# A change to a kernel

A Trainium2 kernel in Tile. Each change is traced through the code before it is run; then its result is given, and at the end why.

## The inputs

From the reference program:

~~~python
D_MODEL = 1024
BATCH = 1
SEQ = 256
DEPTH = 1
CHUNK = 64
SB_BLOCK = 128
SB_HEADS = 8
SB_HEAD_DIM = 64
SB_WIDTH = SB_HEADS * SB_HEAD_DIM
RET_HEADS = 8
RET_QK_DIM = 64
RET_V_DIM = 128
RET_QK_WIDTH = RET_HEADS * RET_QK_DIM
RET_V_WIDTH = RET_HEADS * RET_V_DIM
IN_COLS = 3 * SB_WIDTH + 2 * RET_QK_WIDTH + 2 * RET_V_WIDTH
N_BRANCHES = 2
ROPE_BASE = 10000.0
N_GROUPS = 4
EXPERTS_PER_GROUP = 4
N_EXPERTS = N_GROUPS * EXPERTS_PER_GROUP
TOP_K_IN_GROUP = 2
D_FF_EXPERT = 512
EPS = 1e-6
kernel_name = "hybrid_stickbreak_retention_hmoe"
_drawn_inputs = setup_inputs
def setup_inputs(seed: int = 0) -> dict:
    key = jax.random.key(seed)
    ks = jax.random.split(key, 20)
    f32 = jnp.float32
    def w(k, shape, fan_in):
        return jax.random.normal(k, shape, f32) * (fan_in ** -0.5)
    def gain(k, shape):
        return 1.0 + 0.02 * jax.random.normal(k, shape, f32)
    L = DEPTH
    return {
        "x": jax.random.normal(ks[0], (BATCH, SEQ, D_MODEL), f32),
        "norm_mix_g": gain(ks[1], (L, D_MODEL)),
        "w_in": w(ks[2], (L, D_MODEL, IN_COLS), D_MODEL),
        "w_gate": w(ks[3], (L, D_MODEL, N_BRANCHES * D_MODEL), D_MODEL),
        "b_gate": 0.02 * jax.random.normal(ks[4], (L, N_BRANCHES * D_MODEL), f32),
        "w_sb_out": w(ks[5], (L, SB_WIDTH, D_MODEL), SB_WIDTH),
        "w_ret_out": w(ks[6], (L, RET_V_WIDTH, D_MODEL), RET_V_WIDTH),
        "ret_norm_g": gain(ks[7], (L, RET_V_WIDTH)),
        "w_out": w(ks[8], (L, D_MODEL, D_MODEL), D_MODEL),
        "norm_ffn_g": gain(ks[9], (L, D_MODEL)),
        "w_group_router": w(ks[10], (L, D_MODEL, N_GROUPS), D_MODEL),
        "b_group_router": 0.01 * jax.random.normal(ks[11], (L, N_GROUPS), f32),
        "w_expert_router": w(ks[12], (L, D_MODEL, N_EXPERTS), D_MODEL),
        "b_expert_router": 0.01 * jax.random.normal(ks[13], (L, N_EXPERTS), f32),
        "w_exp_gate": w(ks[14], (L, N_EXPERTS, D_MODEL, D_FF_EXPERT), D_MODEL),
        "w_exp_up": w(ks[15], (L, N_EXPERTS, D_MODEL, D_FF_EXPERT), D_MODEL),
        "w_exp_down": w(ks[16], (L, N_EXPERTS, D_FF_EXPERT, D_MODEL), D_FF_EXPERT),
        "norm_final_g": gain(ks[17], (D_MODEL,)),
    }
def setup_inputs(seed=0):
    import zlib
    import numpy as np
    out = dict(_drawn_inputs(seed))
    spreads = {}
    factors = {'b_gate': 4.699,
     'ret_norm_g': 22.508,
     'b_group_router': 32.787,
     'b_expert_router': 28.134,
     'norm_final_g': 8.255,
     'norm_ffn_g': 7.38}
    for name, (base, spread) in spreads.items():
        noise = np.random.default_rng([zlib.crc32(name.encode()), seed]).standard_normal(out[name].shape)
        drawn = base * np.exp(spread * noise) if base else spread * noise
        out[name] = __import__('jax').numpy.asarray(drawn.astype(out[name].dtype))
    for name, factor in factors.items():
        out[name] = (out[name] * factor).astype(out[name].dtype)
    return out
~~~

## The kernel

This version passes the check below.

~~~python
from contextlib import ExitStack
import numpy as np
import concourse.bass as bass
import concourse.tile as tile
from concourse import mybir
from concourse._compat import with_exitstack
F32 = mybir.dt.float32
F32R = mybir.dt.float32r
BF16 = mybir.dt.bfloat16
I32 = mybir.dt.int32
AF = mybir.ActivationFunctionType
ALU = mybir.AluOpType
AX = mybir.AxisListType
P = 128
T = 256
D = 1024
KC = D // P
NB = T // P
NE = 16
CAP = 64
PLACE = 1024
EPS = 1e-6
SLOTS = 27
LIMIT = [
    (0, 19), (1, 22), (7, 23), (17, 24), (19, 25), (21, 26), (25, 27), (27, 28), (29, 29), (30, 32),
    (39, 33), (43, 34), (45, 40), (47, 41), (49, 42), (51, 43), (52, 46), (53, 47), (55, 48), (56, 49),
    (59, 50), (61, 51), (63, 52),
]
C_NU = 0
C_NO = 128
C_TRI = 256
C_COS = 384
C_SIN = 448
C_LT = 576
C_N = 592
def constants():
    c = np.zeros((P, C_N), np.float32)
    i = np.arange(P)
    c[:, C_NU:C_NU + P] = -(i[:, None] >= i[None, :]).astype(np.float32)
    c[:, C_NO:C_NO + P] = -1.0
    c[:, C_TRI:C_TRI + P] = (i[:, None] < i[None, :]) + PLACE * (i[:, None] == i[None, :])
    half = 32
    inv = np.float32(10000.0) ** (-np.arange(half, dtype=np.float32) / np.float32(half))
    ang = np.arange(T, dtype=np.float32)[:, None] * inv.astype(np.float32)[None, :]
    cos = np.cos(ang.astype(np.float64)).astype(np.float32).reshape(NB, P, half)
    sin = np.sin(ang.astype(np.float64)).astype(np.float32).reshape(NB, P, half)
    c[:, C_COS:C_COS + 64] = cos.transpose(1, 0, 2).reshape(P, 64)
    s2 = np.stack([-sin, sin], axis=2)
    c[:, C_SIN:C_SIN + 128] = s2.transpose(1, 0, 2, 3).reshape(P, 128)
    a = np.arange(4)
    c[:, C_LT:C_LT + 16] = np.where(a[None, :] < a[:, None], 0.0, np.finfo(np.float32).tiny).reshape(1, 16)
    lg = np.log(1.0 - 2.0 ** (-5.0 - np.arange(8.0)))
    s = np.arange(P)[:, None]
    t = np.arange(T)[None, :]
    keep = (s // 64) <= (t // 64)
    dist = np.where(keep, np.abs(t - s), 0)
    dec = np.where(keep[None], np.exp(lg[:, None, None] * dist[None]), 0.0) / 8.0
    dec = dec.transpose(1, 0, 2).reshape(P, 8 * T).astype(np.float32)
    return c, np.ascontiguousarray(dec)
R_MG = 0
R_BG = 8
R_RG = 24
R_FG = 32
R_BR = 40
R_WR = 60
R_GN = 220
R_FP = 228
R_N = 236
def pack(ins):
    w = np.concatenate([ins["w_group_router"][0], ins["w_expert_router"][0]], axis=1)
    b = np.concatenate([ins["b_group_router"][0], ins["b_expert_router"][0]])
    return np.ascontiguousarray(np.concatenate([
        ins["norm_mix_g"][0].reshape(KC, P).T,
        ins["b_gate"][0].reshape(16, P).T,
        ins["ret_norm_g"][0].reshape(8, P).T,
        ins["norm_ffn_g"][0].reshape(8, P).T,
        np.broadcast_to(b[None, :], (P, 20)),
        w.reshape(KC, P, 20).transpose(1, 0, 2).reshape(P, 160),
        ins["norm_final_g"].reshape(8, P).T,
        ins["norm_ffn_g"][0].reshape(4, P, 2).transpose(1, 0, 2).reshape(P, 8),
    ], axis=1))
@with_exitstack
def layer(ctx: ExitStack, tc, cst, dec, prm, x, w_in, w_gate, w_sb_out, w_ret_out,
          w_out, w_exp_gate, w_exp_up, w_exp_down, out):
    nc = tc.nc
    pe, act, dve, pool, sp = nc.tensor, nc.scalar, nc.vector, nc.gpsimd, nc.sync
    tt, stt = dve.tensor_tensor, dve.scalar_tensor_tensor
    PSUM = bass.MemoryType.PSUM
    big = ctx.enter_context(tc.tile_pool(name="big", bufs=1))
    sm = ctx.enter_context(tc.tile_pool(name="sm", bufs=1))
    pp = {"d": ctx.enter_context(tc.tile_pool(name="ps_d", bufs=4, space=PSUM)),
          "m": ctx.enter_context(tc.tile_pool(name="ps_m", bufs=2, space=PSUM))}
    pairs = ExitStack()
    pairs.__enter__()
    ps_z = pairs.enter_context(tc.tile_pool(name="ps_z", bufs=1, space=PSUM))
    ctx.enter_context(tc.manual_schedule())
    free = list(range(SLOTS))
    held = {}
    uid = [0]
    def take(shape=(P, 2048), dt=F32):
        s = free.pop(0)
        uid[0] += 1
        t = big.tile(list(shape), dt, name=f"b{uid[0]}", tag=f"s{s}")
        held[id(t)] = (s, t)
        return t
    def give(*ts):
        for t in ts:
            free.append(held.pop(id(t))[0])
    def small(shape, dt=F32, name=None, bufs=1, tag=None):
        uid[0] += 1
        return sm.tile(list(shape), dt, name=f"{name}_{uid[0]}", tag=tag or name, bufs=bufs)
    def bank(name="d", dt=F32):
        uid[0] += 1
        return pp[name].tile([P, 512 if dt == F32 else 1024], dt, name=f"p{uid[0]}", tag=name)
    def bank2():
        uid[0] += 1
        return ps_z.tile([P, 2, 512], F32, name=f"z{uid[0]}", tag="z")
    loads = []
    raws = {}
    limit, loaded = [0], [0]
    def cols(w, c0, n):
        return w[:, c0:c0 + n].rearrange("(kc p) n -> p kc n", p=P)
    def rows(w, r0, nk, c0, n):
        return w[r0:r0 + nk * P, c0:c0 + n].rearrange("(kc p) n -> p kc n", p=P)
    def plan(key, shape, parts, hook=None):
        loads.append((key, shape, parts, hook))
    def pump():
        while loads and loaded[0] < limit[0] and free:
            key, shape, parts, hook = loads.pop(0)
            t = raws[key] = take(shape)
            loaded[0] += 1
            for i, (at, src) in enumerate(parts):
                sp.dma_start(t[at], src)
                if hook:
                    hook(i)
    def along_k(src, pieces):
        n = src.shape[1] // pieces
        cuts = [slice(i * n, (i + 1) * n) for i in range(pieces)]
        return [((slice(None), c), src[:, c]) for c in cuts]
    def drop(key):
        give(raws.pop(key))
    par = small([P, R_N], F32, "par")
    act.dma_start(par, prm)
    xt = take([P, NB, D])
    cw = take([P, 2048])
    con = cw[:, 0:C_N]
    chunks = [(q, tb) for q in range(2) for tb in range(NB)]
    def load_x(i):
        q, tb = chunks[i]
        sp.dma_start(xt[:, tb, 512 * q:512 * q + 512], x[0, tb * P:(tb + 1) * P, 512 * q:512 * q + 512])
    load_x(0)
    load_x(1)
    ones = small([P, P], BF16, "ones")
    dve.memset(ones, 1.0)
    identr = small([P, P], F32R, "identr")
    ident = cw[:, 2048 - P:2048]
    pool.memset(ident, 1.0)
    pool.affine_select(ident, ident, pattern=[[1, P]], compare_op=ALU.is_equal, fill=0.0, base=0,
                       channel_multiplier=-1)
    dve.tensor_copy(identr, ident)
    ident = identr.bitcast(F32)
    mhalf = small([P, 4], F32, "mhalf")
    pool.memset(mhalf, -0.5)
    def keep_warm(n, name="m"):
        ps = bank(name)
        for _ in range(4 * n):
            pe.matmul(ps[:, 0:P], ones, ones, start=True, stop=True)
    units = []
    def dense_a(tag, w, c0, ncol, rhs, evac, nk=KC):
        width = 2048 // nk
        for r in range(ncol // width):
            key = (tag, r)
            plan(key, [P, nk, width], along_k(cols(w, c0 + r * width, width), 1))
            uw = width // 2
            for j in range(2):
                units.append(dict(key=key, sl=(slice(None), slice(j * uw, (j + 1) * uw)), last=j == 1,
                                  shape=(nk, uw), kind="a", x=rhs, evac=evac,
                                  chunk=(r * width + j * uw) // P))
    def dense_b(tag, w, c0, widths, lhs, evac, pieces=1, hook=None):
        at = 0
        for width in widths:
            nk = 2048 // width
            for r in range(KC // nk):
                key = (tag, at, r)
                plan(key, [P, nk, width], along_k(rows(w, r * nk * P, nk, c0 + at, width), pieces), hook)
                uk = nk // 2
                for j in range(2):
                    units.append(dict(key=key, sl=(slice(uk * j, uk * j + uk), slice(None)), last=j == 1,
                                      shape=(uk, width), kind="b", x=lhs, evac=evac,
                                      cols=slice(at, at + width), k0=r * nk + j * uk))
                pieces, hook = 1, None
            at += width
    xh = take([P, KC, T], F32R)
    xl = take([P, KC, T], F32R)
    X = (xh, xl)
    splits = [take([P, 2, 1024], F32R) for _ in range(3)]
    scr = cw[:, C_N + 704:C_N + 1216]
    split_done = [0]
    views = {}
    def split_parts(i):
        u = units[i]
        raw = raws[u["key"]][:, u["sl"][0], u["sl"][1]]
        hi, lo = [splits[i % 3][:, h, :].rearrange("p (a b) -> p a b", a=u["shape"][0]) for h in range(2)]
        views[i] = (hi, lo)
        act.activation(hi, raw, AF.Copy)
        yield
        tt(lo, raw, hi.bitcast(F32), op=ALU.subtract)
        if u["last"]:
            drop(u["key"])
        split_done[0] += 1
        pump()
        yield
    def split_to(n):
        while split_done[0] <= min(n, len(units) - 1):
            list(split_parts(split_done[0]))
    acc = [None]
    deferred = []
    def kth(x, k):
        return x[k // 4][:, k % 4, :] if isinstance(x, list) else x[:, k, :]
    def mm_unit(i):
        u = units[i]
        wh, wl = views.pop(i)
        h, l = u["x"]()
        nk, width = u["shape"]
        outs = []
        if u["kind"] == "a":
            for c in range(width // P):
                ps = bank()[:, 0:T]
                cs = slice(c * P, (c + 1) * P)
                for k in range(nk):
                    pe.matmul(ps, wh[:, k, cs], h[:, k, :], start=k == 0, stop=False)
                    pe.matmul(ps, wh[:, k, cs], l[:, k, :], start=False, stop=False)
                for k in range(nk):
                    pe.matmul(ps, wl[:, k, cs], h[:, k, :], start=False, stop=k == nk - 1)
                outs.append((u["chunk"] + c, ps))
        else:
            if u["k0"] == 0:
                acc[0] = [bank()[:, 0:width] for _ in range(NB)]
            ps = acc[0]
            for n, (a, b) in enumerate(((h, wh), (l, wh), (h, wl))):
                for j in range(nk):
                    k = u["k0"] + j
                    for tb in range(NB):
                        pe.matmul(ps[tb], kth(a, k)[:, tb * P:(tb + 1) * P], b[:, j, :],
                                  start=n == 0 and k == 0, stop=n == 2 and k == KC - 1)
            if u["k0"] + nk == KC:
                outs.append((u["cols"], ps))
        split_to(i + LA)
        run = deferred[:]
        deferred.clear()
        for f in run:
            f()
        for where, ps in outs:
            u["evac"](where, ps)
    A = {}
    def act_tile(name, shape, dt=F32):
        if name not in A:
            A[name] = take(shape, dt)
        return A[name]
    def rstd_of(ss, n, name):
        r = small(ss.shape, F32, name, bufs=2)
        pool.tensor_scalar(r, ss, 1.0 / n, EPS, op0=ALU.mult, op1=ALU.add)
        r2 = small(ss.shape, F32, name + "p", bufs=2)
        pool.tensor_tensor(r2, r, mhalf[:, 0:ss.shape[-1]], op=ALU.pow)
        return r2
    rx = [None]
    rb = cw[:, C_N + 192:C_N + 192 + 2 * T].rearrange("p (a t) -> p a t", a=2)
    csr = cw[:, C_N:C_N + 192].rearrange("p (b k f) -> p b k f", b=NB, k=3)
    def ev_qk(which):
        def f(c, ps):
            t = act_tile("sbqk", [P, 2, 4, T])
            tt(t[:, which, c, :], ps, rb[:, 1 - which, :], op=ALU.mult)
        return f
    def ev_tok(name, n, func=AF.Copy):
        def f(cs, ps):
            t = act_tile(name, [P, NB, n])
            for tb in range(NB):
                act.activation(t[:, tb, cs], ps[tb], func, scale=rx[0][:, tb:tb + 1])
        return f
    def ev_rot(which):
        def f(cs, ps):
            t = act_tile("rot", [P, 2, NB, 512])
            for tb in range(NB):
                s4 = ps[tb].rearrange("p (h b f) -> p h b f", h=8, b=2)
                d4 = t[:, which, tb, :].rearrange("p (h b f) -> p h b f", h=8, b=2)
                u = scr
                u4 = u.rearrange("p (h b f) -> p h b f", h=8, b=2)
                tt(d4, s4, csr[:, tb, 0:1, None, :].rearrange("p a b f -> p a b f").to_broadcast([P, 8, 2, 32]),
                   op=ALU.mult)
                for b in range(2):
                    tt(u4[:, :, b, :], s4[:, :, 1 - b, :], csr[:, tb, 1 + b:2 + b, :].to_broadcast([P, 8, 32]),
                       op=ALU.mult)
                tt(t[:, which, tb, :], t[:, which, tb, :], u, op=ALU.add)
        return f
    def gate(which, c):
        return act_tile(f"g{c // 4}", [P, 2, 4, T])[:, which, c % 4, :]
    def ev_gate(c, ps):
        g = gate(c // 8, c % 8)
        tt(g, ps, rb[:, 0, :], op=ALU.mult)
        deferred.append(lambda: act.activation(g, g, AF.Sigmoid, bias=par[:, R_BG + c:R_BG + c + 1]))
    w0 = w_in[0]
    dense_b("sbv", w0, 1024, [512], lambda: X, ev_tok("sbv", 512), pieces=2,
            hook=lambda i: [load_x(2), load_x(3)] if i == 0 else None)
    dense_a("sbk", w0, 512, 512, lambda: X, ev_qk(1))
    dense_a("sbq", w0, 0, 512, lambda: X, ev_qk(0))
    dense_b("rq", w0, 1536, [512], lambda: X, ev_rot(0))
    dense_b("rk", w0, 2048, [512], lambda: X, ev_rot(1))
    dense_b("rv", w0, 2560, [512, 512], lambda: X, ev_tok("rvt", D))
    plan("dct", [P, 8, T], [(slice(None), dec.rearrange("p (h t) -> p h t", h=8))])
    dense_b("rg", w0, 3584, [512, 512], lambda: X, ev_tok("rgt", D, AF.Silu))
    u_gate = len(units)
    dense_a("gt", w_gate[0], 0, 2048, lambda: X, ev_gate)
    n_in = len(units)
    comb = []
    def combined():
        return [[t[:, h] for t in comb] for h in range(2)]
    def ev_sb(c, ps):
        g = gate(0, c)
        tt(g, ps, g, op=ALU.mult)
    def ev_ret(c, ps):
        g, g0 = gate(1, c), gate(0, c)
        tt(g, ps, g, op=ALU.mult)
        tt(g, g, g0, op=ALU.add)
        def rest():
            if c % 4 == 0:
                comb.append(take([P, 2, 4, T], F32R))
            hi, lo = [comb[c // 4][:, h, c % 4, :] for h in range(2)]
            act.activation(hi, g, AF.Copy)
            tt(lo, g, hi.bitcast(F32), op=ALU.subtract)
            if c % 4 == 3:
                give(A[f"g{c // 4}"])
        if c == 7:
            rest()
        else:
            deferred.append(rest)
    ssh = small([P, 4, NB], F32, "ssh")
    hn, hT = [], []
    wo_cols = []
    def ev_out(cs, ps):
        for tb in range(NB):
            tt(xt[:, tb, cs], ps[tb], xt[:, tb, cs], op=ALU.add)
        wo_cols.extend(slice(c, c + 256) for c in range(cs.start, cs.stop, 256))
    def kcs(n):
        return range(wo_cols[n].start // P, wo_cols[n].stop // P)
    def transpose_h(n, tbs=range(NB)):
        if len(hT) == n:
            hT.append({})
        for tb in tbs:
            b = bank("m")
            for a, k in enumerate(kcs(n)):
                pe.transpose(b[:, a * P:(a + 1) * P], xt[:, tb, k * P:(k + 1) * P], ident)
            hT[n][tb] = small([P, 2, P], F32, "hT", 2, "pt")
            act.activation(hT[n][tb], b[:, 0:T].rearrange("p (k t) -> p k t", k=2), AF.Copy)
    def squares(n, eng, tbs=range(NB)):
        cs = wo_cols[n]
        for tb in tbs:
            j, v, a = bank("d")[:, 0:cs.stop - cs.start], xt[:, tb, cs], ssh[:, n, tb:tb + 1]
            if eng is act:
                act.activation(j, v, AF.Square, accum_out=a)
            else:
                stt(j, v, 1.0, v, op0=ALU.mult, op1=ALU.mult, accum_out=a)
    def row_part(h, n, tb):
        hi, v = hn[0][:, tb, wo_cols[n]], xt[:, tb, wo_cols[n]]
        if h == 0:
            act.activation(hi, v, AF.Copy)
        else:
            tt(hn[1][:, tb, wo_cols[n]], v, hi.bitcast(F32), op=ALU.subtract)
    def logits(lp, n, tbs=range(NB)):
        for a, k in enumerate(kcs(n)):
            for tb in tbs:
                pe.matmul(lp[:, tb, 0:20], hT[n][tb][:, a, :], wr[:, k, :], start=k == 0,
                          stop=k == KC - 1, skip_group_check=True)
    dense_a("so", w_sb_out[0], 0, 1024, lambda: (A["ysbT"][:, 0], A["ysbT"][:, 1]), ev_sb, nk=4)
    dense_a("ro", w_ret_out[0], 0, 1024, lambda: (A["yrh"], A["yrl"]), ev_ret)
    n1 = len(units)
    n_so = n1 - 8
    dense_b("wo", w_out[0], 0, [512, 256, 256], combined, ev_out)
    NP = NE // 2
    def plan_rows(which, w, i):
        for r in range(4):
            e = [w[0, 2 * i + j][256 * r:256 * r + 256].rearrange("(p k) n -> p k n", k=2) for j in range(2)]
            plan((which, i, r), [P, 2, 2, 512], [((slice(None), j), e[j]) for j in range(2)])
    def plan_down(i):
        for r in range(4):
            e = rows(w_exp_down[0, 2 * i + r // 2], 256 * (r % 2), 2, 0, D)
            cut = (i, r) == (NP - 1, 3)
            plan(("d", i, r), [P, 2, D],
                 [((slice(None), k), e[:, k]) for k in range(2)] if cut else [(slice(None), e)])
    STEPS = [("g", 0), ("u", 0)]
    for i in range(NP - 1):
        if i == 3:
            STEPS += [("d", i), ("g", i + 1), ("u", i + 1)]
        elif i == NP - 2:
            STEPS += [("g", i + 1), ("u", i + 1), ("d", i)]
        else:
            STEPS += [("g", i + 1), ("d", i), ("u", i + 1)]
    STEPS.append(("d", NP - 1))
    n_before = len(loads)
    for which, i in STEPS:
        if which == "d":
            plan_down(i)
        else:
            plan_rows(which, w_exp_gate if which == "g" else w_exp_up, i)
    expert_loads = loads[n_before:]
    key, shape, parts, hook = loads[2]
    loads[2] = (key, shape, parts, lambda i: sp.dma_start(con, cst))
    keep_warm(4)
    limit[0] = LIMIT[0][1]
    pump()
    LA = 3
    xg = take([P, 4, 512])
    def x_turn(i):
        q, tb = chunks[i]
        ps = bank("m")
        for k in range(4):
            c = 4 * q + k
            pe.transpose(ps[:, k * P:(k + 1) * P], xt[:, tb, c * P:(c + 1) * P], ident)
        tt(xg[:, i, :].rearrange("p (k t) -> p k t", k=4), ps.rearrange("p (k t) -> p k t", k=4),
           par[:, R_MG + 4 * q:R_MG + 4 * q + 4][:, :, None].to_broadcast([P, 4, P]), op=ALU.mult)
    def x_part(h, i):
        q, tb = chunks[i]
        return X[h][:, 4 * q:4 * q + 4, tb * P:(tb + 1) * P]
    def x_hi(i):
        act.activation(x_part(0, i), xg[:, i, :].rearrange("p (k t) -> p k t", k=4), AF.Copy)
    def x_lo(i, eng):
        eng.tensor_tensor(x_part(1, i), xg[:, i, :].rearrange("p (k t) -> p k t", k=4), x_part(0, i).bitcast(F32),
                          op=ALU.subtract)
    x_turn(0)
    x_hi(0)
    x_turn(1)
    keep_warm(3)
    x_hi(1)
    x_lo(0, dve)
    x_lo(1, pool)
    first = split_parts(0)
    next(first)
    x_turn(2)
    x_hi(2)
    next(first)
    x_turn(3)
    x_hi(3)
    x_lo(2, pool)
    x_lo(3, pool)
    split_to(1)
    give(xg)
    sq = take([P, NB, D])
    ssx = small([P, NB], F32, "ssx")
    for tb in range(NB):
        stt(sq[:, tb, :], xt[:, tb, :], 1.0, xt[:, tb, :], op0=ALU.mult, op1=ALU.mult, accum_out=ssx[:, tb:tb + 1])
    split_to(LA - 1)
    give(sq)
    rx[0] = rstd_of(ssx, D, "rx")
    tri = small([P, P], BF16, "tri")
    idb = small([P, P], BF16, "idb")
    wr = par[:, R_WR:R_WR + 160].rearrange("p (k e) -> p k e", k=KC)
    lt = small([P, 16], F32, "lt")
    iota = small([P, CAP], F32, "iota")
    def norm_tables():
        ps = bank("m")
        for tb in range(NB):
            pe.transpose(ps[:, tb * P:(tb + 1) * P], rx[0][:, tb:tb + 1].to_broadcast([P, P]), ident)
        act.activation(rb[:, 0, :], ps[:, 0:T], AF.Copy)
        act.activation(rb[:, 1, :], ps[:, 0:T], AF.Copy, scale=0.125)
    def rotary_tables():
        for tb in range(NB):
            r = rx[0][:, tb:tb + 1]
            dve.tensor_scalar(csr[:, tb, 0, :], con[:, C_COS + 32 * tb:C_COS + 32 * tb + 32], r, None, op0=ALU.mult)
            dve.tensor_scalar(csr[:, tb, 1:3, :].rearrange("p a f -> p (a f)"),
                              con[:, C_SIN + 64 * tb:C_SIN + 64 * tb + 64], r, None, op0=ALU.mult)
    def late_consts():
        pool.iota(iota, pattern=[[1, CAP]], base=PLACE, channel_multiplier=0, allow_small_or_imprecise_dtypes=True)
        dve.tensor_copy(tri, con[:, C_TRI:C_TRI + P])
        dve.tensor_copy(lt, con[:, C_LT:C_LT + 16])
        dve.tensor_copy(idb, ident)
        tt(wr, wr, par[:, R_FG:R_FG + 8][:, :, None].to_broadcast([P, KC, 20]), op=ALU.mult)
    def hilo(hi, lo, src):
        act.activation(hi, src, AF.Copy)
        stt(lo, src, 1.0, hi.bitcast(F32), op0=ALU.mult, op1=ALU.subtract)
    def causal(t):
        v = bass.AP(tensor=t.tensor, offset=t.offset, ap=[t.ap[0], [512, 2], [256, 2], [1, P]])
        pool.affine_select(v, v, pattern=[[0, 2], [0, 2], [1, P]], compare_op=ALU.is_ge, fill=0.0,
                           base=-1, channel_multiplier=-1)
    def scores(z, kT, qT, p, chain):
        for sb in range(2):
            for j in range(2):
                r = slice(64 * j, 64 * j + 64)
                o = z[:, j, 0:T] if sb == 0 else z[:, j, T:T + P]
                pe.matmul(o, kT[r, p, sb * P:(sb + 1) * P], qT[r, p, sb * P:T],
                          start=sb == 0 or not chain, stop=not chain, skip_group_check=True)
    def sb_steps():
        tmp = take([P, 2, 2, 512])
        parts = take([P, 2048], F32R)
        nu = parts[:, 1536:1536 + P]
        dve.tensor_copy(nu, con[:, C_NU:C_NU + P])
        s_hi, s_lo = [parts[:, 768 * k:768 * k + 768].rearrange("p (j n) -> p j n", j=2) for k in range(2)]
        sbqk, sbv = A.pop("sbqk"), A.pop("sbv")
        ysbT = act_tile("ysbT", [P, 2, 4, T], F32R)
        Z = {}
        def s1(p):
            z = Z[p] = bank2()
            scores(z, sbqk[:, 1], sbqk[:, 0], p, True)
            e, zz = tmp[:, p % 2, :, 0:384], z[:, :, 0:384]
            act.activation(e, zz, AF.Abs)
            act.activation(e, e, AF.Exp, scale=-1.0)
            act.activation(e, e, AF.Ln, bias=1.0)
            stt(e, zz, 0.0, e, op0=ALU.max, op1=ALU.add)
            causal(tmp[:, p % 2])
        def s1b(p):
            hilo(s_hi, s_lo, tmp[:, p % 2, :, 0:384])
            act.activation(small([P, 1], F32, "early"), mhalf[:, 0:1], AF.Exp)
        def s2(p):
            z, t = Z[p], tmp[:, p % 2]
            for j in range(2):
                for part in (s_hi, s_lo):
                    pe.matmul(z[:, j, 0:384], nu, part[:, j], start=False, stop=False, skip_group_check=True)
                pe.matmul(z[:, j, P:T], con[:, C_NO:C_NO + P], t[:, j, T:384], start=False, stop=True,
                          skip_group_check=True)
            act.activation(t[:, :, 0:384], z[:, :, 0:384], AF.Exp)
            causal(t)
        def s3(p):
            t = tmp[:, p % 2]
            y = bank("m")
            for sb in range(2):
                for j in range(2):
                    h = 2 * p + j
                    pe.matmul(y[64 * j:64 * j + 64, sb * P:T], sbv[:, sb, 64 * h:64 * h + 64],
                              t[:, j, 0:T] if sb == 0 else t[:, j, T:384],
                              start=sb == 0, stop=sb == 1, skip_group_check=True)
            hilo(ysbT[:, 0, p, :], ysbT[:, 1, p, :], y[:, 0:T])
        s1(0)
        yield
        for p in range(4):
            s1b(p)
            yield
            yield
            s2(p)
            yield
            if p < 3:
                s1(p + 1)
            s3(p)
            yield
        give(tmp, parts, sbqk, sbv)
    def ret_steps():
        rot = A.pop("rot")
        rqkT = take([P, 2, 4, T])
        dct = raws.pop("dct")
        for which in range(2):
            for q in range(2):
                ps = bank("m").rearrange("p (c t) -> p c t", c=2)
                for c in range(2):
                    hp = 2 * q + c
                    for tb in range(NB):
                        pe.transpose(ps[:, c, tb * P:(tb + 1) * P], rot[:, which, tb, hp * P:(hp + 1) * P], ident)
                act.activation(rqkT[:, which, 2 * q:2 * q + 2, :], ps, AF.Copy)
                if q == 0:
                    yield
            if which == 0:
                yield
        give(rot)
        rvt, rgt = A.pop("rvt"), A.pop("rgt")
        sig = take([P, NB, D])
        yield
        ws = [sig.rearrange("p b (c n) -> p b c n", c=2)[:, b] for b in range(2)]
        yr = (act_tile("yrh", [P, KC, T], F32R), act_tile("yrl", [P, KC, T], F32R))
        Y = {}
        def r1(p):
            z = bank2()
            scores(z, rqkT[:, 1], rqkT[:, 0], p, False)
            w = ws[p % 2]
            tt(w[:, :, 0:T], z[:, :, 0:T], dct[:, 2 * p:2 * p + 2, :], op=ALU.mult)
            tt(w[:, :, T:384], z[:, :, T:384], dct[:, 2 * p:2 * p + 2, 0:P], op=ALU.mult)
        def r2(p):
            w = ws[p % 2]
            y = bank("d")
            for tb in range(NB):
                for j in range(2):
                    h = 2 * p + j
                    o = y[:, (tb * 2 + j) * P:(tb * 2 + j + 1) * P]
                    hs = slice(h * P, (h + 1) * P)
                    pe.matmul(o, w[:, j, tb * P:(tb + 1) * P], rvt[:, 0, hs], start=True, stop=tb == 0)
                    if tb:
                        pe.matmul(o, w[:, j, T:384], rvt[:, 1, hs], start=False, stop=True)
            act.activation(scr, y, AF.Square)
            ssr = small([P, 4], F32, "ssr", 2)
            dve.tensor_reduce(ssr, scr.rearrange("p (g e) -> p g e", g=4), axis=AX.X, op=ALU.add)
            Y[p] = (y, rstd_of(ssr, 128, "rr"))
        def r2b(p):
            y, rr = Y.pop(p)
            for tb in range(NB):
                for j in range(2):
                    hs = slice((2 * p + j) * P, (2 * p + j + 1) * P)
                    g = tb * 2 + j
                    stt(rgt[:, tb, hs], y[:, g * P:(g + 1) * P], rr[:, g:g + 1], rgt[:, tb, hs],
                        op0=ALU.mult, op1=ALU.mult)
        def r3(p):
            ps = bank("m").rearrange("p (c t) -> p c t", c=2)
            for j in range(2):
                h = 2 * p + j
                for tb in range(NB):
                    pe.transpose(ps[:, j, tb * P:(tb + 1) * P], rgt[:, tb, h * P:(h + 1) * P], ident)
            for j in range(2):
                h = 2 * p + j
                g = par[:, R_RG + h:R_RG + h + 1]
                act.activation(yr[0][:, h, :], ps[:, j, :], AF.Copy, scale=g)
            for j in range(2):
                h = 2 * p + j
                g = par[:, R_RG + h:R_RG + h + 1]
                stt(yr[1][:, h, :], ps[:, j, :], g, yr[0][:, h, :].bitcast(F32), op0=ALU.mult, op1=ALU.subtract)
        for n in range(9):
            if 3 <= n < 7:
                r2b(n - 3)
            if 2 <= n < 6:
                r2(n - 2)
            if n < 4:
                r1(n)
            if n >= 5:
                r3(n - 5)
            if n < 8:
                yield
        give(sig, rqkT, rvt, rgt, dct)
    def set_limit(i):
        limit[0] = max(n for u, n in LIMIT if u <= i)
        pump()
    def step(g):
        return next(g, "end") == "end"
    sbg, retg = sb_steps(), ret_steps()
    sb_done = ret_done = False
    i = 0
    while i < n_in:
        set_limit(i)
        if i == 3:
            norm_tables()
        if i == 8:
            late_consts()
            rotary_tables()
        mm_unit(i)
        i += 1
        if not sb_done and i >= 13:
            sb_done = step(sbg)
        elif sb_done and not ret_done and i >= u_gate - 3:
            ret_done = step(retg)
        pump()
    while not ret_done:
        ret_done = step(retg)
    give(xh, xl, cw)
    while i < n1:
        set_limit(i)
        mm_unit(i)
        i += 1
        if i == n_so:
            give(A["ysbT"])
    give(A["yrh"], A["yrl"])
    hn.append(take([P, NB, D], F32R))
    limit[0] = 10 ** 6
    lp = bank2()
    nu = len(units)
    while i < nu - 1:
        pump()
        mm_unit(i)
        i += 1
        if i == n1 + 5:
            transpose_h(0)
            squares(0, act)
            for tb in range(NB):
                row_part(0, 0, tb)
        if i == nu - 2:
            logits(lp, 0)
            transpose_h(1)
            squares(1, act)
            for tb in range(NB):
                row_part(0, 1, tb)
            give(splits[(i - 1) % 3])
            hn.append(take([P, NB, D], F32R))
            for n in range(2):
                for tb in range(NB):
                    row_part(1, n, tb)
        if i == nu - 1:
            logits(lp, 1)
            give(splits[(i - 1) % 3], comb[0])
            transpose_h(2)
            squares(2, act)
            for tb in range(NB):
                row_part(0, 2, tb)
            for tb in range(NB):
                row_part(1, 2, tb)
            for n in (1, 2):
                pool.tensor_tensor(ssh[:, 0, :], ssh[:, 0, :], ssh[:, n, :], op=ALU.add)
            pool.tensor_scalar(ssh[:, 0, :], ssh[:, 0, :], 1.0 / D, EPS, op0=ALU.mult, op1=ALU.add)
    pump()
    wh, wl = views.pop(i)
    wo_cols.append(units[i]["cols"])
    cs = wo_cols[3]
    h, l = combined()
    prods = [(a, b, j) for a, b in ((h, wh), (l, wh), (h, wl)) for j in range(4)]
    rh2 = small([P, 2, NB], F32, "rh")
    rh = rh2[:, 1, :]
    L = small([P, NB, 20], F32, "L")
    L5 = L.rearrange("p b (g e) -> p b g e", g=5)
    E5 = [P, 5, 4, 4]
    cmp = small([P, 96], F32, "cmp")
    n5 = small([P, NB, 5, 4], F32, "n5")
    gl, en = L[:, :, 0:4], n5[:, :, 1:5, :]
    mask = small([P, NB, 4, 4], BF16, "mask")
    mk = mask.rearrange("p b g e -> p b (g e)")
    either = small([P, NB, 8], BF16, "either")
    rank = small([P, NB, 8], F32, "rank")
    def last_products(tb, n0, n1):
        for n in range(n0, n1):
            a, b, j = prods[n]
            pe.matmul(acc[0][tb], kth(a, 4 + j)[:, tb * P:(tb + 1) * P], b[:, j, :], start=False,
                      stop=n == len(prods) - 1)
    def residual(tb):
        tt(xt[:, tb, cs], acc[0][tb], xt[:, tb, cs], op=ALU.add)
    def row_norm(tb):
        squares(3, dve, [tb])
        yield
        stt(rh2[:, 0, tb:tb + 1], ssh[:, 3, tb:tb + 1], 1.0 / D, ssh[:, 0, tb:tb + 1], op0=ALU.mult, op1=ALU.add)
        pool.tensor_tensor(rh[:, tb:tb + 1], rh2[:, 0, tb:tb + 1], mhalf[:, 0:1], op=ALU.pow)
        yield
    def choose(tb):
        stt(L[:, tb, :], lp[:, tb, 0:20], rh[:, tb:tb + 1], par[:, R_BR:R_BR + 20], op0=ALU.mult, op1=ALU.add)
        yield
        c = cmp[:, 0:80]
        c5 = c.rearrange("p (g i j) -> p g i j", g=5, i=4)
        tt(c5, L5[:, tb][:, :, None, :].to_broadcast(E5), L5[:, tb][:, :, :, None].to_broadcast(E5), op=ALU.subtract)
        yield
        c = c.rearrange("p (a b) -> p a b", b=16)
        tt(c, c, lt[:, None, :].to_broadcast([P, 5, 16]), op=ALU.is_ge)
        dve.tensor_reduce(n5[:, tb].rearrange("p g i -> p (g i)"), cmp[:, 0:80].rearrange("p (a j) -> p a j", j=4),
                          axis=AX.X, op=ALU.add)
        stt(mask[:, tb], en[:, tb], 2.0, n5[:, tb, 0, :][:, :, None].to_broadcast([P, 4, 4]), op0=ALU.is_lt,
            op1=ALU.is_gt)
        m2 = mk[:, tb].rearrange("p (i j) -> p i j", j=2)
        tt(either[:, tb], m2[:, :, 0], m2[:, :, 1], op=ALU.max)
        yield
    def onehot(k, tb, rank):
        pt = small([P, 4, CAP], F32R, "pt", 2)
        tt(pt, iota[:, None, :].to_broadcast([P, 4, CAP]),
           rank[:, 4 * k:4 * k + 4][:, :, None].to_broadcast([P, 4, CAP]), op=ALU.is_equal)
        return pt
    last_products(0, 0, 12)
    residual(0)
    row_part(0, 3, 0)
    list(row_norm(0))
    row_part(1, 3, 0)
    last_products(1, 0, 2)
    logits(lp, 2)
    last_products(1, 2, 6)
    transpose_h(3, [0])
    last_products(1, 6, 12)
    logits(lp, 3, [0])
    residual(1)
    row_part(0, 3, 1)
    transpose_h(3, [1])
    give(comb[1], splits[i % 3])
    xgt = take([P, KC, T])
    pump()
    def rows_onto(q, tb):
        for h in range(2):
            pe.matmul(F[q][tb], identr, hn[h][:, tb, 512 * q:512 * q + 512], start=h == 0, stop=False,
                      skip_group_check=True)
    best, norm = choose(0), row_norm(1)
    next(best)
    next(norm)
    next(best)
    next(norm)
    next(best)
    F = [[bank("d") for _ in range(NB)] for _ in range(2)]
    rows_onto(0, 0)
    logits(lp, 3, [1])
    rp = [bank("m") for _ in range(NB)]
    pe.matmul(rp[0][:, 0:8], tri, either[:, 0, :], start=True, stop=True)
    pe.matmul(rp[1][:, 0:8], ones, either[:, 0, :], start=True, stop=False)
    rows_onto(0, 1)
    rows_onto(1, 0)
    act.activation(rank[:, 0, :], rp[0][:, 0:8], AF.Copy)
    list(choose(1))
    pe.matmul(rp[1][:, 0:8], tri, either[:, 1, :], start=False, stop=True)
    pe.matmul(rp[1][:, 8:16], ones, either[:, 0, :], start=True, stop=False)
    pe.matmul(rp[1][:, 8:16], ones, either[:, 1, :], start=False, stop=True)
    pt0 = [onehot(0, tb, rp[tb]) for tb in range(NB)]
    row_part(1, 3, 1)
    give(xt)
    pump()
    cmax = small([P, 1], F32, "cmax")
    cnt = small([P, 1], I32, "cnt")
    act.activation(rank[:, 1, :], rp[1][:, 0:8], AF.Copy)
    dve.tensor_reduce(cmax, rp[1][:, 8:16], axis=AX.X, op=ALU.max)
    dve.tensor_copy(cnt, cmax)
    sel = small([P, NB, 4], F32, "sel")
    dve.tensor_scalar(sel, n5[:, :, 0, :], 0.0, None, op0=ALU.is_equal)
    def selb(tb):
        return sel[:, tb, :, None].to_broadcast([P, 4, 4])
    pairs.close()
    pairs.__enter__()
    ctx.push(pairs)
    pp["g"] = pairs.enter_context(tc.tile_pool(name="ps_g", bufs=2, space=PSUM, reuse_waits="tile"))
    fp = par[:, R_FP:R_FP + 8]
    cm = small([P, NB, NP, 3], F32, "cm")
    cmb = small([P, NB, NP, 3, 3], BF16, "cmb")
    y2, work, gs = [], {}, {}
    def features(c2, c):
        return slice(256 * c2 + c, 256 * c2 + 256, 2)
    def gather(k, pt, cs=range(4)):
        for c2 in cs:
            ps = bank("m").rearrange("p (c s) -> p c s", c=2)
            for tb in range(NB):
                for h in range(2):
                    for c in range(2):
                        pe.matmul(ps[:, c, :], hn[h][:, tb, features(c2, c)], pt[tb].rearrange("p e s -> p (e s)"),
                                  start=c == 0 and tb == 0 and h == 0, stop=c == 1 and tb == 1 and h == 1,
                                  skip_group_check=True)
            tt(xgt[:, 2 * c2:2 * c2 + 2, :], ps,
               fp[:, 2 * c2:2 * c2 + 2][:, :, None].to_broadcast([P, 2, 2 * P]), op=ALU.mult)
    def places(i):
        pb = work["pb"].rearrange("p (b e s) -> p b e s", b=NB, e=2)
        for tb in range(NB):
            tt(pb[:, tb], iota[:, None, :].to_broadcast([P, 2, CAP]),
               rank[:, tb, i:i + 1][:, :, None].to_broadcast([P, 2, CAP]), op=ALU.is_equal)
    def tables(i):
        pb = work["pb"].rearrange("p (b e s) -> p b (e s)", b=NB, e=2)
        gp = bank("m")[:, 0:9]
        for tb in range(NB):
            pe.matmul(gp, pb[:, tb], cmb[:, tb, i].rearrange("p a c -> p (a c)"), start=tb == 0, stop=tb == 1)
        g = gs[i] = small([P, 4], F32, "share", bufs=2)
        dve.tensor_reduce(g[:, 1:4], gp.rearrange("p (a c) -> p c a", a=3), axis=AX.X, op=ALU.add)
        for j in range(2):
            r = slice(64 * j, 64 * j + 64)
            tt(g[r, 0:1], g[r, 2 + j:3 + j], g[r, 1:2], op=ALU.mult)
        ps = bank("m", BF16)
        for tb in range(NB):
            pe.transpose(ps[:, tb * P:(tb + 1) * P], pb[:, tb], idb)
        act.activation(work["S"][i % 2], ps[:, 0:T], AF.Copy)
    def after(key):
        drop(key)
        if not work and key == ("u", 0, 0):
            w = take([P, 2048])
            work.update(b=w[:, 0:512], ht=[w[:, 512 + 512 * k:1024 + 512 * k].rearrange("p (f s) -> p f s", f=4)
                                           for k in range(2)],
                        pb=w[:, 1536:1664].bitcast(BF16))
        if not y2 and key == ("u", 0, 1):
            w = take([P, 2048], F32R)
            y2.append(w[:, 0:1024].rearrange("p (h n) -> p h n", h=2))
            work["S"] = [w[:, 1024 + T * k:1024 + T * k + T] for k in range(2)]
        pump()
    def proj(i, which, ps, hook):
        o = 64 * (i % 4)
        for r in range(4):
            if hook:
                hook(r)
            w = raws[(which, i, r)]
            for k in range(2):
                c = 2 * r + k
                for j in range(2):
                    pe.matmul(ps[64 * j:64 * j + 64, :], xgt[:, c, o:o + 64], w[:, j, k, :],
                              start=c == 0, stop=c == KC - 1)
            after((which, i, r))
    def gate(i, hook=None):
        g = bank("g")
        proj(i, "g", g, hook)
        return g
    def silu(i, g):
        act.activation(work["b"], g, AF.Silu, scale=gs[i][:, 1:2])
    def up(i, hook=None):
        u = bank("g")
        proj(i, "u", u, hook)
        stt(work["b"], u, gs[i][:, 0:1], work["b"], op0=ALU.mult, op1=ALU.mult)
    def hidden(i):
        hps = bank("m").rearrange("p (f s) -> p f s", f=4)
        for f in range(4):
            pe.transpose(hps[:, f, :], work["b"][:, f * P:(f + 1) * P], ident)
        act.activation(work["ht"][i % 2], hps, AF.Copy)
    def down(i, hook=None):
        ht = work["ht"][i % 2]
        ys = [(bank(b), cs) for b, cs in zip("gm", pieces(i))]
        for r in range(4):
            if hook:
                hook(r)
            w = raws[("d", i, r)]
            j = r // 2
            for y, cs in ys:
                for k in range(2):
                    f = 2 * (r % 2) + k
                    for q in range(2):
                        pe.matmul(y[64 * q:64 * q + 64, cs], ht[:, f, 64 * j:64 * j + 64],
                                  w[:, k, 512 * q + cs.start:512 * q + cs.stop],
                                  start=r == 0 and k == 0, stop=r == 3 and k == 1)
            after(("d", i, r))
        for y, cs in ys:
            hilo(y2[0][:, 0, cs], y2[0][:, 1, cs], y[:, cs])
    def pieces(i):
        n = 2 if i == NP - 1 else 1
        return [slice(512 // n * c, 512 // n * (c + 1)) for c in range(n)]
    def scatter(i, last=False):
        for cs in pieces(i):
            for h in range(2):
                for tb in range(NB):
                    for q in range(2):
                        r = slice(64 * q, 64 * q + 64)
                        pe.matmul(F[q][tb][:, cs], work["S"][i % 2][r, tb * P:(tb + 1) * P], y2[0][r, h, cs],
                                  start=False, stop=last and h == 1 and cs.stop == 512, skip_group_check=True)
    def shares():
        one = [cmp[:, 32 * k:32 * k + 32].rearrange("p (b g e) -> p b g e", b=NB, g=4) for k in range(2)]
        for k in range(2):
            for tb in range(NB):
                stt(one[k][:, tb], en[:, tb], float(k), selb(tb), op0=ALU.is_equal, op1=ALU.mult)
        v = small([P, 2, NB], F32, "v")
        pr = cmp[:, 64:96].rearrange("p (b e) -> p b e", b=NB)
        of = [o.rearrange("p b g e -> p b (g e)") for o in one]
        for k in range(2):
            tt(pr, L[:, :, 4:20], of[k], op=ALU.mult)
            dve.tensor_reduce(v[:, k, :], pr, axis=AX.X, op=ALU.add)
        gm = small([P, NB, 1], F32, "gm")
        dve.tensor_reduce(gm, gl, axis=AX.X, op=ALU.max)
        gd = small([P, NB, 4], F32, "gd")
        tt(gd, gl, gm.to_broadcast([P, NB, 4]), op=ALU.subtract)
        act.activation(gd, gd, AF.Exp)
        e2 = small([P, NB], F32, "e2")
        tt(e2, v[:, 1, :], v[:, 0, :], op=ALU.subtract)
        act.activation(e2, e2, AF.Exp)
        yield
        gs = small([P, NB], F32, "gs")
        dve.tensor_reduce(gs, gd, axis=AX.X, op=ALU.add)
        den = small([P, NB], F32, "den")
        stt(den, e2, 1.0, gs, op0=ALU.add, op1=ALU.mult)
        dve.reciprocal(den, den)
        yield
        for tb in range(NB):
            c = cm[:, tb, :, 1:3]
            pairs = "p (i j) -> p i j"
            stt(pr[:, tb, :], of[1][:, tb, :], e2[:, tb:tb + 1], of[0][:, tb, :], op0=ALU.mult, op1=ALU.add)
            dve.tensor_scalar(c, pr[:, tb, :].rearrange(pairs, j=2), den[:, tb:tb + 1], None, op0=ALU.mult)
            dve.tensor_copy(cm[:, tb, :, 0:1], rh[:, tb:tb + 1][:, :, None].to_broadcast([P, NE // 2, 1]))
        yield
        for a in range(3):
            part = cmb[:, :, :, a, :].rearrange("p b i c -> p (b i) c")
            rest = cm.rearrange("p b i c -> p (b i) c")
            dve.tensor_copy(part, rest)
            if a < 2:
                tt(rest, rest, part, op=ALU.subtract)
        yield
    def head(first):
        pt = pt0 if first else [onehot(0, tb, rank[:, tb, :]) for tb in range(NB)]
        parts = shares() if first else iter(())
        gather(0, pt, [0])
        def ahead(r):
            if r < 3:
                gather(0, pt, [r + 1])
            next(parts, None)
        def early(r):
            if first and r == 0:
                rows_onto(1, 1)
            if r == 1:
                places(0)
            if r == 2:
                tables(0)
                silu(0, g0)
        g0 = gate(0, ahead)
        up(0, early)
        for i in range(1, NP):
            def in_gate(r):
                if r == 2:
                    tables(i)
                    if i != 4:
                        hidden(i - 1)
            def in_up(r):
                if r == 2 and i < NP - 1:
                    scatter(i - 1)
                if r == 2 and i == NP - 1:
                    for q in range(2):
                        final_gain(q)
            if i == 4:
                pt = [onehot(1, tb, rank[:, tb, :]) for tb in range(NB)]
                gather(1, pt, [0, 1])
                hidden(3)
                gather(1, pt, [2, 3])
                down(3)
            places(i)
            g = gate(i, in_gate)
            silu(i, g)
            if first and i == 2:
                most.append(nc.values_load(cnt[0:1, 0:1], min_val=0, max_val=T))
            if i != 4 and i < NP - 1:
                down(i - 1)
            up(i, in_up)
    def tail():
        i = NP - 1
        def in_first(r):
            if r == 2:
                hidden(i)
        def in_second(r):
            if r == 1:
                scatter(i - 1)
        down(i - 1, in_first)
        down(i, in_second)
    final = []
    def final_gain(q):
        if len(final) < 2:
            if not final:
                final.append(take([P, 2048])[:, 0:D])
            ps = bank("m")
            for k in range(4):
                c = R_GN + 4 * q + k
                pe.transpose(ps[:, k * P:(k + 1) * P], par[:, c:c + 1].to_broadcast([P, P]), ident)
            act.activation(final[0][:, 512 * q:512 * q + 512], ps, AF.Copy)
            if q == 1:
                final.append(take([P, NB, D]))
    halves = [slice(0, 512), slice(512, D)]
    def finish():
        o = final[1]
        gfin = final[0]
        ssf = small([P, NB, 2], F32, "ssf")
        rf = [small([P, 2], F32, f"rf{tb}") for tb in range(NB)]
        scatter(NP - 1, True)
        for tb in range(NB):
            for q in range(2):
                act.activation(o[:, tb, halves[q]], F[q][tb], AF.Square, scale=D ** -0.5, accum_out=ssf[:, tb, q:q + 1])
            tt(o[:, tb, halves[0]], F[0][tb], gfin[:, halves[0]], op=ALU.mult)
            stt(rf[tb][:, 0:1], ssf[:, tb, 0:1], EPS, ssf[:, tb, 1:2], op0=ALU.add, op1=ALU.add)
            pool.tensor_tensor(rf[tb][:, 1:2], rf[tb][:, 0:1], mhalf[:, 0:1], op=ALU.pow)
        for tb in range(NB):
            r = rf[tb][:, 1:2]
            act.activation(o[:, tb, halves[0]], o[:, tb, halves[0]], AF.Copy, scale=r)
            act.dma_start(out[0, tb * P:(tb + 1) * P, halves[0]], o[:, tb, halves[0]])
            stt(o[:, tb, halves[1]], F[1][tb], r, gfin[:, halves[1]], op0=ALU.mult, op1=ALU.mult)
            sp.dma_start(out[0, tb * P:(tb + 1) * P, halves[1]], o[:, tb, halves[1]])
    most = []
    head(True)
    assert not loads
    kept = (dict(raws), dict(held), list(free))
    with tc.If(most[0] <= CAP) as fits:
        tail()
        finish()
    with fits.Else():
        for d, k in zip((raws, held), kept):
            d.clear()
            d.update(k)
        tail()
        free[:] = kept[2]
        with tc.For_i(0, T // CAP - 1, 1):
            dve.tensor_scalar(rank, rank, -float(CAP), None, op0=ALU.add)
            loads.extend(expert_loads)
            pump()
            scatter(NP - 1)
            head(False)
            tail()
        finish()
_INS = ["x", "w_in", "w_gate", "w_sb_out", "w_ret_out", "w_out",
        "w_exp_gate", "w_exp_up", "w_exp_down"]
_OUT = (1, T, D)
def kernel(**inputs):
    import concourse.bacc as _bacc
    from concourse.bass_utils import run_bass_kernel_spmd as _run
    ins = {k: np.ascontiguousarray(v) for k, v in inputs.items()}
    cst, dec = constants()
    feed = {"cst": cst, "dec": dec, "prm": pack(ins)}
    feed.update({f"in_{k}": ins[k] for k in _INS})
    nc = _bacc.Bacc("TRN2", target_bir_lowering=False, num_devices=1, dynamic_dma_scratch_size=1024)
    args = [nc.dram_tensor(k, a.shape, mybir.dt.from_np(a.dtype), kind="ExternalInput").ap()
            for k, a in feed.items()]
    args.append(nc.dram_tensor("out_0", _OUT, F32, kind="ExternalOutput").ap())
    with tile.TileContext(nc) as tc:
        layer(tc, *args)
    r = _run(nc, [feed], core_ids=[0])
    return r.results[0]["out_0"]
~~~

## The check

Each version is built for the chip and then run in the instruction-level simulator with its race detector on. The run must end, and the outputs must be finite and agree with the reference within bounds. A version can fail by a data race, a semaphore race, a deadlock, NaN or inf, wrong values, a read of memory that it has not written, or a refusal by the build. The simulator fills memory that was never written with NaN and refuses most reads of bytes that still belong to an earlier tile. Tile gives a tile its slot at its first write; tiles of one tag take their slots in the order in which the code first writes them, while other ready work may be reordered; a deadlock over slots is found when the kernel is built.

## Change 1, to the kernel above

~~~diff
--- before.py
+++ after.py
@@ -365,10 +365,22 @@
             act.activation(hi, v, AF.Copy)
         else:
             tt(hn[1][:, tb, wo_cols[n]], v, hi.bitcast(F32), op=ALU.subtract)
+    def logits_early(lp, n):
+        for a, k in enumerate(kcs(n)):
+            for tb in range(NB):
+                g = 32 * (2 * a + tb)
+                pe.matmul(lp[g:g + 20, 1, P:2 * P], wr[:, k, :], hT[n][tb][:, a, :], start=n == 0, stop=n == 2,
+                          skip_group_check=True, tile_position=(0, g))
+    def logits_turn(lp, part):
+        for a in range(2):
+            for tb in range(NB):
+                g = 32 * (2 * a + tb)
+                pe.matmul(lp[:, tb, 0:20], part[g:g + 20, :], ident[g:g + 20, g:g + 20], start=a == 0, stop=False,
+                          skip_group_check=True, tile_position=(g, 0))
     def logits(lp, n, tbs=range(NB)):
         for a, k in enumerate(kcs(n)):
             for tb in tbs:
-                pe.matmul(lp[:, tb, 0:20], hT[n][tb][:, a, :], wr[:, k, :], start=k == 0,
+                pe.matmul(lp[:, tb, 0:20], hT[n][tb][:, a, :], wr[:, k, :], start=False,
                           stop=k == KC - 1, skip_group_check=True)
     dense_a("so", w_sb_out[0], 0, 1024, lambda: (A["ysbT"][:, 0], A["ysbT"][:, 1]), ev_sb, nk=4)
     dense_a("ro", w_ret_out[0], 0, 1024, lambda: (A["yrh"], A["yrl"]), ev_ret)
@@ -664,7 +676,7 @@
             for tb in range(NB):
                 row_part(0, 0, tb)
         if i == nu - 2:
-            logits(lp, 0)
+            logits_early(lp, 0)
             transpose_h(1)
             squares(1, act)
             for tb in range(NB):
@@ -675,7 +687,7 @@
                 for tb in range(NB):
                     row_part(1, n, tb)
         if i == nu - 1:
-            logits(lp, 1)
+            logits_early(lp, 1)
             give(splits[(i - 1) % 3], comb[0])
             transpose_h(2)
             squares(2, act)
@@ -744,9 +756,13 @@
     list(row_norm(0))
     row_part(1, 3, 0)
     last_products(1, 0, 2)
-    logits(lp, 2)
+    logits_early(lp, 2)
+    part = small([P, P], F32, "part", 2, "pt")
+    for g in range(0, P, 32):
+        act.activation(part[g:g + 20, :], lp[g:g + 20, 1, P:2 * P], AF.Copy)
     last_products(1, 2, 6)
     transpose_h(3, [0])
+    logits_turn(lp, part)
     last_products(1, 6, 12)
     logits(lp, 3, [0])
     residual(1)
~~~

### Trace

1. The diff, hunk by hunk.
- Hunk 1: new `logits_early` writes `lp[g:g+20, 1, P:2*P]`, with `wr` stationary, `hT[n][tb]` moving, column tile `(0, g)`. New `logits_turn` writes `lp[:, tb, 0:20]` from `part[g:g+20]` and `ident[g:g+20, g:g+20]`, row tile `(g, 0)`. `logits` now always has `start=False`.
- Hunks 2 and 3: `logits(lp, 0)` and `logits(lp, 1)` become `logits_early`.
- Hunk 4: `logits(lp, 2)` becomes `logits_early(lp, 2)`. A tile `part` [128,128] fp32 joins tag "pt" (bufs 2). Four ScalarE copies fill it from `lp`, and `logits_turn` follows `transpose_h(3, [0])`.

2. Layout of `lp`. `bank2()` gives [128, 2, 512] fp32, so `lp[:, 0]` is one bank and `lp[:, 1]` the next. The early sums lie in the second bank, columns 128..255. The final logits lie in columns 0..19 of bank `tb`. For `tb = 1` both regions share the second bank.

3. `logits_early` by hand. `wo_cols` holds 0:256 and 256:512 (from the 512 group), then 512:768, then 768:1024, so `kcs(n)` = 2n, 2n+1.
- n=0: (a,tb) = (0,0) g=0 k=0; (0,1) g=32 k=0; (1,0) g=64 k=1; (1,1) g=96 k=1. All four have `start=True`.
- n=1: the same four g with k=2,3, accumulating.
- n=2: k=4,5 with `stop`.

Does one start clear another group's bits? The Trainium skill, page "PSUM — Partial Sum Buffer", states that a first matmul clears the bits of its bank only on the quadrants it writes. Each output has 20 partitions inside its own quadrant 0, 1, 2 or 3, so the four groups stay independent. Shapes: K=128, M=20, N=128, both operands fp32. The output starts at partition g, equal to the column position. Quadrant g ends with the transposed partial logits for k = a, a+2, a+4 of token block tb.

4. The copies into `part`. `act.activation(part[g:g + 20, :], lp[g:g + 20, 1, P:2 * P], AF.Copy)` runs for g = 0, 32, 64, 96. It reads exactly the partitions and columns written in step 3 and writes rows g..g+19. `logits_turn` reads `part[g:g + 20, :]`, the same rows; rows 20..31 of each quadrant are never touched. `ident` at this point is `identr.bitcast(F32)`, fully written by `dve.tensor_copy(identr, ident)`, and its block [g:g+20, g:g+20] is a 20×20 identity that starts at partition g like `part`.

5. Slots of tag "pt", two of them, in first-write order: hT00, hT01, hT10, hT11, hT20, hT21, part, hT30, hT31, then the one-hot tiles. Before the change hT30 followed hT21 directly. Is there a cycle?
- `part` needs a slot of hT20 or hT21. Both are last read by `logits_early(lp, 2)`, which stands before the copies and which the copies depend on anyway.
- hT30 takes the other slot, freed by the same call.
- hT31 needs `part` or hT30 released. `logits_turn` and `logits(lp, 3, [0])` both precede `transpose_h(3, [1])`.
- `pt0[0]` needs one slot while hT31 is live. The other holder was released above, and hT31 is released by `logits(lp, 3, [1])`, which precedes the `onehot` calls.

Every wait points backward in code order. Size: `part` is 512 bytes per partition against 1024 for hT, so the tag does not grow.

6. `logits_turn` by hand, in issue order.
- m1: a=0, tb=0, g=0, row tile 0, first bank, columns 0..19, 128 partitions, `start=True`.
- m2: a=0, tb=1, g=32, row tile 32, second bank, `start=True`.
- m3: a=1, tb=0, g=64, row tile 64, first bank, same bytes as m1, accumulating.
- m4: a=1, tb=1, g=96, row tile 96, second bank, same bytes as m2, accumulating.

Each computes `part[g:g+20].T @ I`, giving [128 tokens, 20]. m2 clears the bits of the whole second bank, including columns 128..255. That loses nothing: the data stays, the early groups ended at n=2, and m2 reads `part[32:52]`. Tile serializes the four ScalarE reads of that bank against m2's write, since they are two engines in one bank of one tensor.

7. Values. After m1 and m3 the first bank holds k = 0..5 for tb=0, and `logits(lp, 3, [0])` adds k=6,7 with `start=False` onto bits set by m1. The second bank gets m2, m4 and later `logits(lp, 3, [1])`. Between them no matmul starts in either bank, because `last_products` goes to `acc[0]` in pool "d", `rows_onto(0, 0)` goes to `F[0][0]`, also in pool "d", and the transposes go to pool "m". If the writes were ordered, the sum would cover all eight chunks, and `choose` reads it unchanged.

8. Are m1 and m3 kept apart, and m2 and m4? m1 and m3 write the same bank, all four quadrants, from row tiles 0 and 64, each with K=20 inside one 32-row strip. The Trainium skill, page "TensorE: Matmul & The Clock Gate", states that matmuls start and end in program order, but that matmuls on distinct row groups run concurrently, starting about 4 ns apart. Four such matmuls back to back therefore overlap. The PSUM page adds that different column tiles may share a bank, while different row tiles may not access one bank at once: software must synchronize them, and such a pair raises the collision error or gives wrong sums.

What stands between m1 and m3? Only m2, on a third row tile and the other bank. Tile gives two TensorE instructions on one tile queue order only, which does not suffice across row tiles, and both write the single tile `lp`. A wait might arise from the inputs: m3 needs copy g=64, m1 needs copy g=0. All four copies are issued before `last_products(1, 2, 6)` and `transpose_h(3, [0])`, and such a wait concerns ScalarE progress, not the completion of m1. Swapping `tb` in the inner loop spaces the two writers by one instruction without ordering them. No printed line adds a dependency or a drain. The same holds for m2 and m4 on the second bank.

9. Remaining neighbours on TensorE. `logits_early` uses four column tiles on disjoint partitions of one bank, all with full rows, which step 8's rule allows. `logits(lp, 3, [0])` uses all 128 rows, which overlap every row group, and twelve minus six `last_products` matmuls lie between it and m4. The removed calls carried no wait beyond reads of hT and `wr`, which the new calls repeat.

10. Weighing. Operands, slots, written regions and arithmetic close in steps 3 to 7. The open fault is step 8: two TensorE writes from different row tiles into one bank and the same bytes, m1 with m3 and m2 with m4, with nothing but queue order between them. It is present on every schedule, since no completion wait links them. A smaller risk comes earlier, a refusal at build of the 20-row tiles or of the column position 96; the printed positions match the operands' start partitions, so it ranks lower. The forecast is a PSUM bank conflict reported as a data race in `logits_turn`.

Verdict before the run: it fails with a data race (chance of passing: 30 in 100).

### Result

The version failed with a data race.

~~~text
PsumBankConflict: PSUM bank conflict (core 0): PE WRITE(z192_2089) and the earlier PE WRITE(z192_2089) both use PSUM bank 6, partitions 0-31, and nothing orders them: the earlier instruction is PE instruction #1567 and engine PE is only synchronized with PE instructions through #1560. PSUM collision: two Tensor Engine matmuls from different row tiles (stationary operands at SBUF partitions 0 and 64, tiling mode 32x128) write the same PSUM bank quadrant (partitions 0-127 and 0-127) without ordering. The PE array runs different row tiles of one tiling mode concurrently; on trn2 this is NRT error 1004 (PSUM_COLLISION) at 4 or more fp32 columns per matmul and silently wrong sums at 1-2 columns.
Prior Instruction I-2362 :  PE Matmult wait:S[Activation_49]>=179 out=[dt.float32@z192_2089_set:[[1024, 128], [1, 20]]] in=[dt.float32@identr_5_80_set:[[128, 20], [1, 20]], dt.float32@part_233_2348_set:[[128, 20], [1, 128]]] start_tensor_calc=True stop_tensor_calc=False tile_size=(32, 128) tile_position=(0, 0) 
Current Instruction I-2364 :  PE Matmult out=[dt.float32@z192_2089_set:[[1024, 128], [1, 20]]] in=[dt.float32@identr_5_80_set+8256:[[128, 20], [1, 20]], dt.float32@part_233_2348_set+8192:[[128, 20], [1, 128]]] start_tensor_calc=False stop_tensor_calc=False tile_size=(32, 128) tile_position=(64, 0) 
~~~

## Trying a fix

Step 8 found it as m1 with m3: the message's PE WRITEs I-2362 and I-2364 on z192_2089, bank 6, come from stationary operands at partitions 0 and 64, tiling mode 32x128, with PE ordered only through #1560, before #1567.

~~~diff
--- before.py
+++ after.py
@@ -376,6 +376,6 @@
             for tb in range(NB):
                 g = 32 * (2 * a + tb)
-                pe.matmul(lp[:, tb, 0:20], part[g:g + 20, :], ident[g:g + 20, g:g + 20], start=a == 0, stop=False,
-                          skip_group_check=True, tile_position=(g, 0))
+                pe.matmul(lp[:, tb, 0:20], part, ident[:, g:g + 20], start=a == 0, stop=False,
+                          skip_group_check=True)
     def logits(lp, n, tbs=range(NB)):
         for a, k in enumerate(kcs(n)):
@@ -759,4 +759,5 @@
     logits_early(lp, 2)
     part = small([P, P], F32, "part", 2, "pt")
+    dve.memset(part, 0.0)
     for g in range(0, P, 32):
         act.activation(part[g:g + 20, :], lp[g:g + 20, 1, P:2 * P], AF.Copy)
~~~

All four matmuls now use all 128 rows, so queue order suffices; column block g of ident still picks rows g..g+19. The full read includes 48 rows that the copies leave out, so the memset supplies zeros there instead of bytes that still belong to an earlier tile. It becomes the first write of part, still between hT21 and hT30, behind logits_early(lp, 2), so the slot order holds. A later fault hidden by the conflict remains the main risk, judged small. Chance of passing: 88 in 100.

The patched version passed the check.

The pass confirms that the patched `logits_turn` runs without the bank conflict and that the kernel's outputs agree within the bounds; it was not run on a chip. The patch cures the fault: all four matmuls span every row group. It gives up the packing into row tiles, and the copies now wait for a memset. The column tiles of `logits_early` stay. Neither hunk was tested alone.

## Why change 1 failed

The deciding rule comes from the message and from the Trainium skill, page "PSUM — Partial Sum Buffer": different row tiles of one tiling mode may not write one bank quadrant at once, and software must order them. The old `logits` calls were safe because each read all 128 rows of `hT` and `wr`, where queue order is enough.

A chip would be harmed too: at 20 fp32 columns, message and skill page both give error 1004 (not run on a chip).

The trace in hindsight. The forecast was right. Step 8 decided it, by naming m1 and m3. The result settles the doubt of step 10: the build accepted the 20-row operands and column position 96. It also bears out step 5, since no slot deadlock arose at build. The second pair of step 8, m2 and m4, was not reached by the failing run; in the patched version both still write the second bank, but with all 128 rows. The values of step 7 were not compared for the failing version; the patched version forms the same sums and passed.

To carry over. When a change packs small-K matmuls into row tiles, list the PSUM bank and the quadrants each one writes, and check that no two different row tiles of one tiling mode write the same bank quadrant with only TensorE queue order between them. Accumulating one sum across row tiles of one tiling mode makes exactly such a pair, unless a wait or an explicit drain orders the two writes.
